# A change to a kernel

A Trainium2 kernel in raw Bass. Each change is traced through the code before it is run; then its result is given, and at the end why.

## The inputs

From the reference program:

~~~python
D_MODEL = 1024
BATCH = 1
SEQ = 512
DEPTH = 2
CHUNK = 64
EPS = 1e-6
N_EVEN = (DEPTH + 1) // 2
N_ODD = DEPTH // 2
A_WIDTH = 512
A_BLOCKS = 8
A_BLOCK = A_WIDTH // A_BLOCKS
CONV_WIDTH = 4
RG_C = 8.0
B_HEADS = 8
B_HEAD_DIM = 64
B_WIDTH = B_HEADS * B_HEAD_DIM
LEFT_CHUNKS = 8
BAND = LEFT_CHUNKS + 1
REL_CLIP = 256
AB_IN = 2 * A_WIDTH + 3 * B_WIDTH
AB_MIX = A_WIDTH + B_WIDTH
C_HEADS = 8
C_DK = 128
C_DV = 128
C_WIDTH = C_HEADS * C_DK
C_IN = 2 * C_HEADS * C_DK + 2 * C_HEADS * C_DV
N_GROUPS = 4
EXPERTS_PER_GROUP = 8
N_EXPERTS = N_GROUPS * EXPERTS_PER_GROUP
TOP_K = 2
D_EXPERT = 512
MOE_BLOCK = 128
kernel_name = "hybrid_rglru_chunkattn_hgrn2_hmoe"
_drawn_inputs = setup_inputs
def setup_inputs(seed: int = 0) -> dict:
    key = jax.random.key(seed)
    ks = jax.random.split(key, 24)
    def nrm(k, shape, scale):
        return jax.random.normal(k, shape, jnp.float32) * scale
    u = jax.random.uniform(ks[11], (N_EVEN, A_WIDTH), jnp.float32, minval=0.9, maxval=0.999)
    log_a = jnp.log(u) / RG_C
    rg_lambda = log_a - jnp.log(-jnp.expm1(log_a))
    return {
        "x": nrm(ks[0], (BATCH, SEQ, D_MODEL), 1.0),
        "norm_mix_g": 1.0 + nrm(ks[1], (DEPTH, D_MODEL), 0.02),
        "norm_ffn_g": 1.0 + nrm(ks[2], (DEPTH, D_MODEL), 0.02),
        "norm_final_g": 1.0 + nrm(ks[3], (D_MODEL,), 0.02),
        "ab_w_in": nrm(ks[4], (N_EVEN, D_MODEL, AB_IN), D_MODEL ** -0.5),
        "ab_conv_w": nrm(ks[5], (N_EVEN, CONV_WIDTH, A_WIDTH), CONV_WIDTH ** -0.5),
        "ab_conv_b": nrm(ks[6], (N_EVEN, A_WIDTH), 0.01),
        "rg_w_a": nrm(ks[7], (N_EVEN, A_BLOCKS, A_BLOCK, A_BLOCK), A_BLOCK ** -0.5),
        "rg_b_a": nrm(ks[8], (N_EVEN, A_WIDTH), 0.01),
        "rg_w_x": nrm(ks[9], (N_EVEN, A_BLOCKS, A_BLOCK, A_BLOCK), A_BLOCK ** -0.5),
        "rg_b_x": nrm(ks[10], (N_EVEN, A_WIDTH), 0.01),
        "rg_lambda": rg_lambda,
        "attn_rel_bias": nrm(ks[12], (N_EVEN, B_HEADS, 2 * REL_CLIP + 1), 0.1),
        "ab_w_out": nrm(ks[13], (N_EVEN, AB_MIX, D_MODEL), AB_MIX ** -0.5),
        "c_w_in": nrm(ks[14], (N_ODD, D_MODEL, C_IN), D_MODEL ** -0.5),
        "c_lb_logits": nrm(ks[15], (N_ODD + 1, C_WIDTH), 0.5),
        "c_norm_g": 1.0 + nrm(ks[16], (N_ODD, C_HEADS * C_DV), 0.02),
        "c_w_out": nrm(ks[17], (N_ODD, C_HEADS * C_DV, D_MODEL), (C_HEADS * C_DV) ** -0.5),
        "moe_router_group": nrm(ks[18], (DEPTH, D_MODEL, N_GROUPS), D_MODEL ** -0.5),
        "moe_router_expert": nrm(ks[19], (DEPTH, D_MODEL, N_EXPERTS), D_MODEL ** -0.5),
        "moe_w_gate": nrm(ks[20], (DEPTH, N_EXPERTS, D_MODEL, D_EXPERT), D_MODEL ** -0.5),
        "moe_w_up": nrm(ks[21], (DEPTH, N_EXPERTS, D_MODEL, D_EXPERT), D_MODEL ** -0.5),
        "moe_w_down": nrm(ks[22], (DEPTH, N_EXPERTS, D_EXPERT, D_MODEL), D_EXPERT ** -0.5),
    }
def setup_inputs(seed=0):
    import zlib
    import numpy as np
    out = dict(_drawn_inputs(seed))
    spreads = {}
    factors = {'norm_final_g': 8.991, 'rg_b_a': 22.563, 'rg_b_x': 5.039, 'c_norm_g': 3.296}
    for name, (base, spread) in spreads.items():
        noise = np.random.default_rng([zlib.crc32(name.encode()), seed]).standard_normal(out[name].shape)
        drawn = base * np.exp(spread * noise) if base else spread * noise
        out[name] = __import__('jax').numpy.asarray(drawn.astype(out[name].dtype))
    for name, factor in factors.items():
        out[name] = (out[name] * factor).astype(out[name].dtype)
    return out
~~~

## The kernel

This version passes the check below. Parts that the changes do not touch are left out, as marked.

~~~python
from contextlib import ExitStack
import numpy as np
import concourse.bass as bass
from concourse import mybir
ALU = mybir.AluOpType
ACT = mybir.ActivationFunctionType
AX = mybir.AxisListType
F32 = mybir.dt.float32
U32 = mybir.dt.uint32
I32 = mybir.dt.int32
P = 128
D = 1024
T = 512
NT = T // P
NC = D // P
# ... lines 16 to 22 left out
NG, NPG = 4, 8
NE = NG * NPG
F = 512
FC = F // P
CAP = 64
BLOCKS = T // CAP
PICK = 4
OFF = float(1 << 20)
SLOTS, SLOT = 9, 8 * 512
# ... lines 32 to 44 left out
        self.eng, self.sem, self.base, self.n = eng, sem, 0, 0
# ... lines 46 to 49 left out
def trunk(nc, x, cols, final_g, ab_w_in, rg_w_a, rg_w_x, bias_rev, ab_w_out, c_w_in, c_w_out, router,
          w_gate, w_up, w_down, out):
    with ExitStack() as ctx:
        def sb(name, shape, dt=F32):
            return ctx.enter_context(nc.sbuf_tensor("sb_" + name, shape, dt))
        def sem(name):
            return ctx.enter_context(nc.semaphore(name))
# ... lines 57 to 69 left out
        eps_t = sb("eps_t", [P, 1])
        warm = sb("warm", [P, 1])
        ss = sb("ss", [P, 5, NT])
        std = sb("std", [P, 5, NT])
        rstd = sb("rstd", [P, 5, NT])
        ring = sb("ring", [P, SLOTS, SLOT])
# ... lines 76 to 91 left out
        y_d = [nc.dram_tensor(f"expert_rows{l}", [2 * T, D], F32).ap() for l in range(2)]
        bias_d = nc.dram_tensor("bias_rows", [HEADS_B, 640], F32).ap()
        ps = [ctx.enter_context(nc.psum_tensor(f"ps{b}", [P, 512], F32)) for b in range(8)]
        at, o = {}, 0
# ... lines 96 to 100 left out
        def carve(base, sizes):
            views, pos = {}, 0
            for name, shape in sizes:
                n = int(np.prod(shape))
                v = base[:, pos:pos + n]
                if len(shape) == 2:
                    v = v.rearrange("p (a b) -> p a b", a=shape[0])
                elif len(shape) == 3:
                    v = v.rearrange("p (a b c) -> p a b c", a=shape[0], b=shape[1])
                views[name] = v
                pos += n
            assert pos <= base.shape[1], (pos, base.shape)
            return views
        def slots(first, count):
            return ring[:, first:first + count, :].rearrange("p a b -> p (a b)")
        def natural(row):
            return row.rearrange("p (c q) -> p q c", c=NC)
        def chunked(row, c=NC):
            return row.rearrange("p (q c) -> p c q", c=c)
        def half_row(row, nb):
            return row.rearrange("p (c q) -> p c q", c=NC)[:, :, nb * 64:(nb + 1) * 64]
        low, high = work[:, 0:NC * T], work[:, NC * T:]
        xT = low.rearrange("p (c t) -> p c t", c=NC)
        xh = ring[:, 8, :].rearrange("p (t d) -> p t d", t=NT)
        xs = ring[:, 5, :].rearrange("p (t d) -> p t d", t=NT)
        m0 = carve(slots(6, 2), [("q", (4, T)), ("k", (4, T)), ("strip", (2, T)), ("s", (3, T)), ("wa", (4, P)),
                                 ("wx", (4, P)), ("mx", (32,)), ("nmx", (32,)), ("sum", (32,)), ("rs", (32,))])
        m0.update(carve(slots(3, 3), [("ga", (4, T)), ("xc", (4, T)), ("r", (4, T)), ("i", (4, T)), ("a", (4, T)),
                                      ("v", (4, T))]))
# ... lines 130 to 132 left out
        m1 = carve(slots(6, 2), [("q", (2, T)), ("kk", (2, T)), ("b", (2, T)), ("v", (2, T)), ("sg", (2, T)),
                                 ("e", (2, T)), ("qk", (2, T)), ("attn", (2, T))])
        m1.update(carve(high, [("f", (T,)), ("eb", (T,)), ("qe", (2, T)), ("dl", (3, P)), ("kh", (3, P)),
                               ("st", (2, 3 * P)), ("sq", (T,)), ("rs", (T,))]))
        m1.update(carve(slots(8, 1), [("y", (8, T))]))
        hx = carve(low, [("hT", (NC, P)), ("junk", (D,)), ("sel", (NT, PICK * CAP)), ("M0", (NT, NE)), ("M1", (NT, NE)),
                         ("M", (NT, NE)), ("S", (NT, NE)), ("em", (NE,)), ("key", (NE,)), ("g4", (NG,)),
                         ("pen", (NG,))])
        me = carve(low, [("xgT", (2, NC, PICK * CAP))])
# ... lines 142 to 148 stand in the diff
        ring_in = [sem(f"ring_in{s}") for s in range(SLOTS)]
        x_in = [sem(f"x_in{t}") for t in range(NT)]
        vec_in, diag_in, router_in, final_in = (sem(n) for n in ("vec_in", "diag_in", "router_in", "final_in"))
        rtab_in, rtab_full, rtab_out, strip_ready = (sem(n) for n in ("rtab_in", "rtab_full", "rtab_out",
                                                                      "strip_ready"))
        strip_in = [sem(f"strip_in{j}") for j in range(2)]
        made, dve_made, diag_zero, eps_made = (sem(n) for n in ("made", "dve_made", "diag_zero", "eps_made"))
        dve_step, pool_step = sem("dve_step"), sem("pool_step")
        lam_in, lam_exp, cl_ready, lb_in, lb_exp = (sem(n) for n in ("lam_in", "lam_exp", "cl_ready", "lb_in",
                                                                     "lb_exp"))
        ss_ready, std_ready, rstd_ready, xh_ready, h_ready = (sem(n) for n in ("ss_ready", "std_ready", "rstd_ready",
                                                                               "xh_ready", "h_ready"))
        out_ready, out_stored = sem("out_ready"), sem("out_stored")
        h_made = sem("h_made")
        xc_ready, rg_x, rg_a, rg_t, rg_m2, rg_m, gelu_in, gelu_t, ya_ready = (
            sem(n) for n in ("xc_ready", "rg_x", "rg_a", "rg_t", "rg_m2", "rg_m", "gelu_in", "gelu_t", "ya_ready"))
        score_max, prob_exp, prob_ready = sem("score_max"), sem("prob_exp"), sem("prob_ready")
        (f_ready, kk_ready, lf_ready, b_ready, sgg_ready, e_sub, e_exp, qk_ready, eb_ready, dl_sub, dl_exp, qe_ready,
         kh_ready, osq_ready, rs_ready, y_ready) = (
            sem(n) for n in ("f_ready", "kk_ready", "lf_ready", "b_ready", "sgg_ready", "e_sub", "e_exp", "qk_ready",
                             "eb_ready", "dl_sub", "dl_exp", "qe_ready", "kh_ready", "osq_ready", "rs_ready",
                             "y_ready"))
        (route_in, route_exp, one_hot, sel_ready, slots_hot, table_ready, flag_ready, router_scaled) = (
            sem(n) for n in ("route_in", "route_exp", "one_hot", "sel_ready", "slots_hot", "table_ready",
                             "flag_ready", "router_scaled"))
        ov_done = sem("more_done")
        moving = sem("moving")
        turning = sem("turning")
        silu_ready, half_out = sem("silu_ready"), sem("half_out")
        scattered = [sem(f"scattered{j}") for j in range(2)]
        yrow_in = [sem(f"yrow_in{t}") for t in range(NT)]
        rsum_ready, act_step = sem("rsum_ready"), sem("act_step")
        ov = [{k: sem(f"more{l}_{k}") for k in ("w", "pe", "dve", "act", "idx", "sel", "scatter", "tab", "tabpe",
# ... lines 182 to 185 left out
        def moe_bank(l, k):
            return (FIRST[l] + k) % 8
# ... lines 188 to 244 left out
        def wait_full(eng, job):
            b, n = bk.jobs[job]
            eng.wait_ge(filled[b], n + 1)
        def wait_drained(eng, job):
            b, n = bk.jobs[job]
            eng.wait_ge(drained[b], n + 1)
        def drains(ins, job):
            ins.then_inc(drained[bk.jobs[job][0]], 1)
        def bank(job):
            return ps[bk.jobs[job][0]]
        loads = [0] * SLOTS
        w0_in, w1_in, e_in = [], [], []
        def place(lst, s):
            loads[s] += 1
            lst.append((s, loads[s]))
        for i in range(7):
            place(w0_in, i % 3)
# ... lines 262 to 268 stand in the diff
                    place(e_in[-1], s)
        def by_partition(w):
# ... lines 271 to 276 stand in the diff
            for t in range(NT):
                sp.dma_start(xs[:, t, :], x[0, t * P:(t + 1) * P, :]).then_inc(x_in[t], 16)
            sp.dma_start(vec[:], cols).then_inc(vec_in, 16)
            def w0_load(i):
                s, _ = w0_in[i]
                src = ab_w_in[0][:, i * 512:(i + 1) * 512] if i < 5 else \
                    ab_w_out[0][:, (i - 5) * 512:(i - 4) * 512]
                sp.dma_start(wblock(s, NC), src.rearrange("(c p) n -> p c n", p=P)).then_inc(ring_in[s], 16)
            w0_load(0)
            w0_load(1)
            sp.wait_ge(diag_zero, 2)
            for dst, src in ((m0["wa"], rg_w_a), (m0["wx"], rg_w_x)):
                for par in range(2):
                    sp.dma_start(dst[64 * par:64 * par + 64, :, 64 * par:64 * par + 64],
                                 src[0, par::2].rearrange("n c d -> c n d")).then_inc(diag_in, 16)
            w0_load(2)
            sp.dma_start(m0["rtab"][0:HEADS_B, 255:639], bias_rev[:, 0:384]).then_inc(rtab_in, 16)
            sp.wait_ge(rtab_full, 2)
            sp.dma_start(bias_d, m0["rtab"][0:HEADS_B, :]).then_inc(rtab_out, 16)
            sp.wait_ge(rtab_out, 16)
            def strip(hd):
                if hd >= 2:
                    wait_drained(sp, ("S", 4 * (hd - 2) + 3))
# ... lines 300 to 304 left out
            row = 2 * NC * (NG + NE)
            width, ffn_at = cols.shape[1], 2 * NC
            for a in range(NC):
                part = slice(16 * a, 16 * a + 16)
                for l in range(2):
                    sp.dma_start(rt[part, l, :, :], bass.AP(
                        tensor=router.tensor, offset=(l * NC + a) * (NG + NE),
                        ap=[[NC * row, 16], [row, NC], [1, NG + NE]])).then_inc(router_in, 16)
# ... lines 313 to 316 left out
            for i in range(3, 7):
                wait_full(sp, last_of[i - 3])
# ... lines 319 to 321 left out
            def weight_load(l, e, part):
                w, (s, _) = (w_gate, w_up, w_down)[part], e_in[l * NE + e][part]
                sp.dma_start(ring[:, s, :], by_partition(w[l, e:e + 1])).then_inc(ring_in[s], 16)
            def moe_loads(l):
                if l == 0:
                    sp.wait_ge(ya_ready, 1)
# ... lines 328 to 343 stand in the diff
                    weight_load(l, e, 0)
                    weight_load(l, e, 1)
                    wait_full(sp, ("dn", l, e - 3))
                    weight_load(l, e, 2)
            def more_loads(l):
                sp.wait_ge(flag_ready, l + 1)
                more = sp.value_load(flag[0:1, l:l + 1], min_val=0, max_val=1)
                o = ov[l]
                with sp.If(more > 0):
                    with sp.Fori(0, NE) as e:
                        srcs = [by_partition(w[l, bass.ds(e, 1)]) for w in (w_gate, w_up, w_down)]
                        sp.wait_ge(o["pe"], e * (4 * (BLOCKS - 1)) + 1)
                        for s in range(3):
                            sp.dma_start(ring[:, s, :], srcs[s]).then_inc(o["w"], 16)
                    sp.wait_ge(o["pe"], NE * 4 * (BLOCKS - 1) + 1)
            moe_loads(0)
# ... lines 360 to 367 stand in the diff
                    sp.dma_start(ring[:, s, :], c_w_in[i]).then_inc(ring_in[s], 16)
                else:
                    nb = i - HEADS_C
                    sp.dma_start(wblock(s, NC), c_w_out[0][:, nb * 512:(nb + 1) * 512]
                                 .rearrange("(c p) n -> p c n", p=P)).then_inc(ring_in[s], 16)
                if i == 3:
                    sp.wait_ge(h_ready, 2 * NT)
                    for part in range(3):
# ... lines 376 to 381 stand in the diff
            sp.wait_ge(out_stored, 16 * NT)
        @block.tensor
        def _(pe):
            def opens(job):
                b, n = bk.jobs[job]
                if n > 0:
                    pe.wait_ge(drained[b], n)
                return ps[b]
            def fills(ins, job):
                ins.then_inc(filled[bk.jobs[job][0]], 1)
            def turn_rows(n, tiles=range(NT)):
                for t in tiles:
                    pe.wait_ge(xh_ready, n // 2 * NT + t + 1)
# ... lines 395 to 401 left out
            def xT_ready(n, tiles=range(NT)):
                for t in tiles:
                    for half in range(2):
                        wait_drained(pe, ("xt", n, t, half))
# ... lines 406 to 436 left out
            def h_cols(t, c):
                return h[:, t, c * P:(c + 1) * P]
# ... lines 439 to 448 left out
            def logits(l, t):
                if t == 0:
                    pe.wait_ge(router_scaled, 2)
                for half in range(2):
                    wait_drained(pe, ("xt", 2 * l + 1, t, half))
# ... lines 454 to 458 left out
            def positions(l, t):
# ... lines 460 to 464 left out
                fills(mm, ("pos", l, t))
            def pick_first(l, t, cs=range(NC)):
                pe.wait_ge(sel_ready, (l * (NE // PICK + 3)) + t + 1)
                for c in cs:
                    if t == 0 and c % 2 == 0:
                        opens(("pick", l, 0, c // 2))
                    dst = bank(("pick", l, 0, c // 2))
                    mm = nc.tensor.matmul(dst[:, (c % 2) * 256:(c % 2) * 256 + PICK * CAP], h_cols(t, c),
                                          hx["sel"][:, t, :], start=(t == 0 and c % 2 == 0),
# ... lines 474 to 488 stand in the diff
                w = wblock(s, NC)
                for m in range(4):
                    job = (name, m)
                    dst = opens(job)
                    for c in range(NC):
                        if name == "v":
                            a, b = xT[:, c, m * P:(m + 1) * P], w[:, c, :]
                        else:
                            a, b = w[:, c, m * P:(m + 1) * P], xT[:, c, :]
# ... lines 498 to 591 left out
                    mm = nc.tensor.matmul(dst[0:CAP, 0:NE], me["A"][:, i // NT, i % NT, :],
                                          me["B"][:, i // NT, i % NT, :], start=(i == 0), stop=(i == 2 * NT - 1))
                fills(mm, ("tab", l))
            def expert(l, e):
# ... lines 596 to 600 left out
                if e == 0:
                    for b in range(4):
                        wait_drained(pe, ("pick", l, 0, b))
                        mm = gate_up(l, three, 0, 0, (2 * b, 2 * b + 1))
                else:
                    if q == 0:
                        for b in range(4):
                            wait_drained(pe, ("pick", l, g, b))
                    mm = gate_up(l, three, g % 2, q)
                fills(mm, ("gu", l, e))
# ... lines 611 to 621 stand in the diff
                opens(("dn", l, e))
                fills(down(l, three), ("dn", l, e))
            def more_blocks(l):
                pe.wait_ge(flag_ready, l + 1)
                more = pe.value_load(flag[0:1, l:l + 1], min_val=0, max_val=1)
                o, per_e = ov[l], BLOCKS - 1
                with pe.If(more > 0):
                    wait_drained(pe, ("dn", l, NE - 1))
# ... lines 630 to 633 left out
                            mm = nc.tensor.matmul(ps[moe_bank(l, 6)][0:CAP, 0:NE], me["A"][:, i // NT, i % NT, :],
                                                  me["B"][:, i // NT, i % NT, :], start=(i == 0), stop=(i == 2 * NT - 1))
                        mm.then_inc(o["tabpe"], 1)
                    with pe.Fori(0, NE) as e:
                        with pe.Fori(0, per_e) as b:
                            n = e * per_e + b
                            pe.wait_ge(o["w"], e * 48 + 48)
                            pe.wait_ge(o["sel"], n + 1)
# ... lines 642 to 742 left out
            for c in range(HEADS_C - 1):
                out_part(1, w1_in[9], m1["y"], 0, 1, c)
            pe.wait_ge(y_ready, HEADS_C)
            out_proj(1, w1_in[8:10], m1["y"], ([HEADS_C - 1] * NT, [HEADS_C - 1, 0, 0, 0]))
            moe(1)
        @block.scalar
        def _(act):
            A = nc.scalar.activation
            def square(n, t, src, dst):
                A(dst, src, ACT.Square, accum_out=ss[:, n, t:t + 1]).then_inc(ss_ready, 1)
# ... lines 753 to 775 stand in the diff
            def copy_raw(l, t):
                job = ("xt", 2 * l + 1, t, 1)
                wait_full(act, job)
                drains(A(hx["hT"][:, 4:8, :], bank(job)[:].rearrange("p (c t) -> p c t", c=4), ACT.Copy), job)
            def mixer_end(l):
                n = 2 * l + 1
                A(warm[:], eps_t[:], ACT.Sqrt).then_inc(act_step, 1)
                for t in range(NT):
# ... lines 784 to 786 left out
                        wait_drained(act, ("out", l, t, nb))
                    if t > 0:
                        act.wait_ge(ss_ready, n * NT + t)
# ... lines 790 to 796 stand in the diff
            A(lbt[:, 2:4, :], lbt[:, 0:2, :], ACT.Exp).then_inc(lb_exp, 1)
            for m in range(4):
                wait_full(act, ("xa", m))
                drains(A(m0["xa"][:, m, 3:3 + T], bank(("xa", m))[:], ACT.Copy), ("xa", m))
            for m in range(4):
                wait_full(act, ("ga", m))
                drains(A(m0["ga"][:, m, :], bank(("ga", m))[:], ACT.Copy), ("ga", m))
            for m in range(4):
                for name, dst, b in (("ra", "r", "b_a"), ("ix", "i", "b_x")):
                    wait_full(act, (name, m))
                    drains(A(m0[dst][:, m, :], bank((name, m))[:], ACT.Sigmoid, bias=at[b][:, m:m + 1]), (name, m))
            act.wait_ge(h_made, NT)
            act.wait_ge(cl_ready, 2)
            for m in range(4):
                wait_drained(act, ("ra", m))
                A(m0["a"][:, m, :], m0["r"][:, m, :], ACT.Exp, scale=cl[:, 0, m:m + 1]).then_inc(rg_a, 1)
            act.wait_ge(rg_a, 4)
            for m in range(4):
                A(m0["r"][:, m, :], m0["r"][:, m, :], ACT.Tanh, scale=cl[:, 1, m:m + 1]).then_inc(rg_t, 1)
            act.wait_ge(gelu_in, 1)
            A(m0["xa"][:, :, 0:T], m0["xa"][:, :, 0:T], ACT.Tanh, scale=GELU_B).then_inc(gelu_t, 1)
            for m in range(4):
                wait_full(act, ("k", m))
                drains(A(m0["k"][:, m, :], bank(("k", m))[:], ACT.Copy), ("k", m))
            act.wait_ge(rg_m2, 1)
            A(m0["xc"], m0["xc"], ACT.Sqrt).then_inc(rg_m, 1)
            for m in range(4):
                wait_full(act, ("v", m))
                drains(A(m0["v"][:, m, :], bank(("v", m))[:], ACT.Copy), ("v", m))
            for n in range(NA + 1):
# ... lines 827 to 831 left out
                if n >= 1:
                    q = n - 1
                    N = (q % NT + 1) * P
                    wait_full(act, ("T", q))
                    if q >= 2:
                        wait_full(act, ("O", q - 2))
                    drains(A(m0["pt"][:, q % 2, 0:N], bank(("T", q))[:, 0:N], ACT.Copy), ("T", q))
            def act_expert(l, e):
# ... lines 840 to 842 left out
                A(me["silu"][64:128, :], ps[moe_bank(l, 7)][0:CAP, :], ACT.Silu).then_inc(silu_ready, 1)
                wait_full(act, ("dn", l, e))
                if e >= 2:
                    act.wait_ge(scattered[e % 2], 16 * (l * (NE // 2) + e // 2))
                A(half_row(me["rows"][0:CAP, e % 2, :], 0), chunked(ps[moe_bank(l, 5)][0:CAP, :]), ACT.Copy
                  ).then_inc(half_out, 1)
            def more_blocks(l):
# ... lines 850 to 852 left out
                with act.If(more > 0):
                    with act.Fori(0, NE * (BLOCKS - 1)) as n:
                        act.wait_ge(o["pe"], n * 4 + 3)
                        A(me["silu"][64:128, :], ps[moe_bank(l, 7)][0:CAP, :], ACT.Silu).then_inc(o["act"], 1)
                        act.wait_ge(o["pe"], n * 4 + 5)
                        A(half_row(me["rows"][0:CAP, 0, :], 0), chunked(ps[moe_bank(l, 5)][0:CAP, :]), ACT.Copy
                          ).then_inc(o["act"], 1)
            def moe(l):
                mixer_end(l)
                for e in range(NE):
                    act_expert(l, e)
                    if e == 2:
# ... lines 865 to 881 stand in the diff
            for H in range(HEADS_C + 2):
                new, G, O = H < HEADS_C, H - 1, H - 2
                core, outp = 0 <= G < HEADS_C, O >= 0
                if core:
# ... lines 886 to 894 left out
                if new:
# ... lines 896 to 899 left out
                    drains(A(m1["f"], bank(("c", H, 0))[:], ACT.Sigmoid), ("c", H, 0))
                if outp:
# ... lines 902 to 904 left out
                    A(m1["sq"], bank(("o", O))[:], ACT.Square).then_inc(osq_ready, 1)
# ... lines 906 to 913 left out
                if outp:
# ... lines 915 to 917 left out
                    drains(A(m1["rs"], bank(("osum", O))[:], ACT.Ln, bias=eps_t[:, 0:1], scale=1.0 / P), ("osum", O))
                    wait_drained(act, ("osum", O))
                    A(m1["rs"], m1["rs"], ACT.Exp, scale=-0.5).then_inc(rs_ready, 1)
                if core:
# ... lines 922 to 924 left out
                    drains(A(m1["kh"].rearrange("p a b -> p (a b)"), bank(("khT", G))[:, 0:3 * P], ACT.Copy), ("khT", G))
                    exp_level(G, 5)
                    exp_level(G, 6)
                if new:
                    wait_full(act, ("c", H, 2))
                    drains(A(m1["v"][:, H % 2, :], bank(("c", H, 2))[:], ACT.Copy), ("c", H, 2))
                if core:
                    exp_level(G, 7)
                if new:
# ... lines 934 to 938 left out
                    drains(A(m1["q"][:, H % 2, :], bank(("c", H, 1))[:], ACT.Silu), ("c", H, 1))
                    wait_full(act, ("c", H, 3))
                    drains(A(m1["sg"][:, H % 2, :], bank(("c", H, 3))[:], ACT.Silu), ("c", H, 3))
# ... lines 942 to 944 left out
        def _(pool):
            g = nc.gpsimd
            st = Steps(pool, pool_step)
            g.memset(eps_t[:], EPS).then_inc(eps_made, 1)
            st.then(g.memset(ident[:], 0.0))
            g.affine_select(out=ident[:], in_=ident[:], compare_op=ALU.not_equal, fill=1.0, base=0,
# ... lines 951 to 959 stand in the diff
            g.iota(iota[:], [[1, CAP]], base=1, channel_multiplier=0, allow_small_or_imprecise_dtypes=True
                   ).then_inc(made, 1)
            g.iota(gkey[:], [[-1, NG]], base=NG, channel_multiplier=0, allow_small_or_imprecise_dtypes=True
# ... lines 963 to 965 left out
            g.iota(tokval[:], [[T, 2], [P, NT]], base=1, channel_multiplier=1,
# ... lines 967 to 969 left out
            for L in range(1, LEVELS + 1):
# ... lines 971 to 978 left out
                ins = g.affine_select(out=w, in_=w, compare_op=ALU.is_gt, fill=0.0, base=m,
                                      pattern=[[2 * m, nb], [0, m]], channel_multiplier=-1)
                if L < LEVELS:
# ... lines 982 to 987 stand in the diff
                                            in_=me["rows"][0:CAP, j, :], in_offset=None,
                                            bounds_check=2 * T - 1, oob_is_err=False)
            def moe(l):
                pool.wait_ge(table_ready, l + 1)
                for e in range(NE):
                    wait_drained(pool, ("dn", l, e))
                    scatter_rows(l, e % 2, ri[:, e:e + 1]).then_inc(scattered[e % 2], 16)
                for j in range(2):
                    pool.wait_ge(scattered[j], 16 * (l + 1) * (NE // 2))
                more_blocks(l)
                pool.sem_inc(ov_done, 1)
# ... lines 999 to 1032 left out
            for H in range(HEADS_C + 1):
# ... lines 1034 to 1055 left out
                    for L in (5, 6, 7):
                        mix_level(G, L)
                if new:
                    wait_drained(pool, ("c", H, 3))
# ... lines 1060 to 1065 stand in the diff
            st = Steps(dve, dve_step)
            def norm_col(n, t):
                dve.wait_ge(std_ready, n * NT + t + 1)
# ... lines 1069 to 1075 stand in the diff
                    job = ("xt", n, t, half)
                    c0 = (n // 2) * NC + half * 4
                    wait_full(dve, job)
                    drains(v.tensor_tensor(xT[:, half * 4:half * 4 + 4, t * P:(t + 1) * P],
                                           bank(job)[:].rearrange("p (c t) -> p c t", c=4),
                                           gain[:, c0:c0 + 4].unsqueeze(2).broadcast_to([P, 4, P]), ALU.mult), job)
            def add_out(l, nb, t):
# ... lines 1083 to 1085 left out
                drains(v.tensor_tensor(hh, chunked(bank(job)[:]), hh, ALU.add), job)
            def copy_raw(l, t):
                job = ("xt", 2 * l + 1, t, 0)
                wait_full(dve, job)
                drains(v.tensor_copy(hx["hT"][:, 0:4, :], bank(job)[:].rearrange("p (c t) -> p c t", c=4)), job)
            def choose(l, t):
# ... lines 1092 to 1105 left out
                drains(v.tensor_scalar(ex[:, t, 0:NG], lg, col(0), None, ALU.subtract), job)
# ... lines 1107 to 1127 left out
            def place_tile(l, t):
# ... lines 1129 to 1134 left out
                for e in range(PICK):
                    ins = select(l, t, e, hx["sel"][:, t, e * CAP:(e + 1) * CAP])
# ... lines 1137 to 1189 left out
            for m in range(4):
# ... lines 1191 to 1194 left out
                for j in (1, 2, 3):
                    ins = v.scalar_tensor_tensor(out=xc, in0=m0["xa"][:, m, j:j + T], scalar=taps[j], in1=xc,
# ... lines 1197 to 1276 left out
            def selections(l, g):
                for t in range(NT):
                    for q in range(PICK):
                        ins = select(l, t, g * PICK + q, me["sel"][:, t, q * CAP:(q + 1) * CAP])
                ins.then_inc(sel_ready, 1)
            def slot_lists(l):
# ... lines 1283 to 1288 left out
                for k in range(2):
                    ins = v.tensor_tensor(me["A"][:, k, :, :], iota[:].unsqueeze(1).broadcast_to([P, NT, CAP]),
                                          place1[:, k, :].unsqueeze(2).broadcast_to([P, NT, CAP]), ALU.is_equal)
                ins.then_inc(slots_hot, 1)
            def row_table(l):
# ... lines 1294 to 1298 left out
                drains(v.tensor_copy(tab[:, 0, :], bank(job)[0:CAP, 0:NE]), job)
# ... lines 1300 to 1304 left out
                v.tensor_tensor(ex, ex, rstd[:, 2 * l + 1, :].unsqueeze(2).broadcast_to([P, NT, 5]), ALU.mult
                                ).then_inc(route_in, 1)
            def gate_values(l):
                dve.wait_ge(route_exp, l + 1)
                st.then(v.tensor_reduce(top[:, 0, :], ex[:, :, 0:NG], AX.X, ALU.add))
                st.then(v.tensor_scalar(top[:, 1, :], ex[:, :, NG], 1.0, None, ALU.add))
                st.then(v.tensor_tensor(top[:, 0, :], top[:, 0, :], top[:, 1, :], ALU.mult))
                st.then(v.reciprocal(gates[:, 0, :], top[:, 0, :]))
                st.then(v.tensor_tensor(gates[:, 1, :], gates[:, 0, :], ex[:, :, NG], ALU.mult))
            def hidden_rows(l):
                by_q = lambda a: a.rearrange("p (q c) -> p q c", c=FC)
                return v.tensor_tensor(me["hrow"][0:CAP, :].rearrange("p (c q) -> p q c", c=FC),
                                       by_q(me["silu"][64:128, :]), by_q(ps[moe_bank(l, 7)][64:128, :]), ALU.mult)
            def dve_expert(l, e):
                g, q = e // PICK, e % PICK
                dve.wait_ge(silu_ready, l * NE + e + 1)
                if e > 0:
                    wait_full(dve, ("ht", l, e - 1))
                drains(hidden_rows(l), ("gu", l, e))
                wait_full(dve, ("ht", l, e))
                if e > 0:
                    wait_full(dve, ("dn", l, e - 1))
                drains(v.tensor_copy(me["hT"], ps[moe_bank(l, 4)][:, 0:FC * CAP]), ("ht", l, e))
                if e < NE - PICK:
# ... lines 1329 to 1336 left out
                if e >= 2:
                    dve.wait_ge(scattered[e % 2], 16 * (l * (NE // 2) + e // 2))
                drains(v.tensor_copy(half_row(me["rows"][0:CAP, e % 2, :], 1), chunked(ps[moe_bank(l, 5)][64:128, :])),
# ... lines 1340 to 1342 left out
            def more_blocks(l):
# ... lines 1344 to 1347 left out
                with dve.If(more > 0):
                    dve.wait_ge(o["pe"], 1)
                    for j in range(2):
                        dve.wait_ge(scattered[j], 16 * (l + 1) * (NE // 2))
                    tab = me["tab"][0:CAP, :, :]
                    with dve.Fori(0, per_e) as b:
# ... lines 1354 to 1356 left out
                        for k in range(2):
                            ins = v.tensor_tensor(me["A"][:, k, :, :], iota[:].unsqueeze(1).broadcast_to([P, NT, CAP]),
                                                  place1[:, k, :].unsqueeze(2).broadcast_to([P, NT, CAP]),
                                                  ALU.is_equal)
                        ins.then_inc(o["tab"], 1)
# ... lines 1362 to 1368 left out
                    with dve.Fori(0, NE) as e:
                        for b in range(per_e):
# ... lines 1371 to 1375 left out
                            for t in range(NT):
                                ins = v.tensor_scalar(me["sel"][:, t, 0:CAP], iota[:], slot_col[:, t:t + 1],
                                                      rstd[:, 2 * l + 1, t:t + 1], ALU.is_equal, ALU.mult)
                            ins.then_inc(o["sel"], 1)
                            dve.wait_ge(o["pe"], n * 4 + 2)
                            v.tensor_tensor(me["xgT"][:, 0, :, 0:CAP],
                                            ps[moe_bank(l, 0)][:].rearrange("p (c s) -> p c s", c=NC),
                                            fg[:, l, :].unsqueeze(2).broadcast_to([P, NC, CAP]), ALU.mult
                                            ).then_inc(o["dve"], 1)
                            dve.wait_ge(o["act"], n * 2 + 1)
                            hidden_rows(l).then_inc(o["dve"], 1)
                            dve.wait_ge(o["pe"], n * 4 + 4)
                            v.tensor_copy(me["hT"], ps[moe_bank(l, 4)][:, 0:FC * CAP]).then_inc(o["dve"], 1)
                            dve.wait_ge(o["act"], n * 2 + 2)
# ... lines 1390 to 1407 stand in the diff
                selections(l, 1)
# ... lines 1409 to 1424 stand in the diff
            st.then(v.tensor_tensor(lb[:], lbt[:, 2, :], lbt[:, 0, :], ALU.mult))
            st.then(v.tensor_scalar(oml[:], lb[:], -1.0, 1.0, ALU.mult, ALU.add))
            moe(0)
            def sub_level(G, L):
                m = P >> L
                nb = T // (2 * m)
# ... lines 1431 to 1440 left out
            def take_level(G, L):
                job = ("lev", G, L)
                src = bank(job)[:].rearrange("p (a b) -> p a b", a=NT)
                dst = m1["attn"][:, G % 2, :].rearrange("p (a b) -> p a b", a=NT)
                wait_full(dve, job)
                if L == 0:
                    if G >= 2:
                        wait_full(dve, ("o", G - 2))
                    drains(v.tensor_tensor(dst, src, ident[:].unsqueeze(1).broadcast_to([P, NT, P]), ALU.mult), job)
                else:
                    wait_drained(dve, ("lev", G, L - 1))
                    drains(v.copy_predicated(dst, masks[:, L - 1, :].bitcast(U32).unsqueeze(1).broadcast_to([P, NT, P]), src), job)
            for H in range(HEADS_C + 2):
# ... lines 1454 to 1484 left out
                if core:
# ... lines 1486 to 1494 left out
                    stt, src = m1["st"][:, G % 2, :], bank(job)
# ... lines 1496 to 1542 left out
~~~

## The check

Each version is built for the chip and then run in the instruction-level simulator with its race detector on. The run must end, and the outputs must be finite and agree with the reference within bounds. A version can fail by a data race, a semaphore race, a deadlock, NaN or inf, wrong values, a read of memory that it has not written, or a refusal by the build. The simulator fills memory that was never written with NaN and refuses most reads of bytes that still belong to an earlier tile.

## Change 1, to the kernel above

~~~diff
--- before.py
+++ after.py
@@ -142,7 +142,7 @@
         me.update(carve(high, [("sel", (NT, PICK * CAP)), ("rows", (2, D)), ("hT", (FC * CAP,)), ("silu", (F,)),
                                ("hrow", (F,)), ("tab", (3, NE)), ("B", (2, NT, NE))]))
         me.update(carve(high[:, NT * PICK * CAP + D:], [("A", (2, NT, CAP)), ("spread", (NT, NE))]))
-        me.update(carve(high, [("fin_g", (D,))]))
+        fin_g = ring[:, 5, 0:D]
         yrows = slots(3, 2).rearrange("p (a d) -> p a d", d=D)
         filled = [sem(f"filled{b}") for b in range(8)]
         drained = [sem(f"drained{b}") for b in range(8)]
@@ -262,7 +262,7 @@
         for l in range(2):
             if l == 1:
                 for i in range(HEADS_C + 2):
-                    place(w1_in, i % 3)
+                    place(w1_in, (0, 2, 1)[i % 3])
             for e in range(NE):
                 e_in.append([])
                 for s in EXPERT_SLOTS[e % 3]:
@@ -271,6 +271,17 @@
             return w.rearrange("a (p c) n -> (a p) (c n)", p=P)
         def wblock(s, n):
             return ring[:, s, :].rearrange("p (c n) -> p c n", c=n)
+        def final_rows(ops, t):
+            by_q = lambda a: a.rearrange("p (q c) -> p q c", c=NC)
+            return ops.scalar_tensor_tensor(out=by_q(xh[:, t, :]), in0=natural(h[:, t, :]), scalar=rstd[:, 4, t:t + 1],
+                                            in1=by_q(fin_g), op0=ALU.mult, op1=ALU.mult)
+        def rows_back(eng, l, tiles):
+            for j in range(2):
+                eng.wait_ge(scattered[j], 16 * (l + 1) * (NE // 2))
+            eng.wait_ge(ov_done, l + 1)
+            back = y_d[l].rearrange("(k t p) d -> t p k d", k=2, t=NT)
+            for t in tiles:
+                eng.dma_start(yrows[:, 2 * t:2 * t + 2, :], back[t]).then_inc(yrow_in[t], 16)
         block = ctx.enter_context(nc.Block())
         @block.sync
         def _(sp):
@@ -328,16 +339,19 @@
                     wait_full(sp, ("O", NA - 1))
                     for e, part in ((0, 0), (0, 1), (0, 2), (1, 0), (1, 1), (1, 2), (2, 2)):
                         weight_load(l, e, part)
+                    for part in range(2):
+                        wait_full(sp, ("out", l, NT - 1, part))
+                        weight_load(l, 2, part)
                 else:
                     wait_full(sp, ("c", HEADS_C - 1, 3))
-                    weight_load(l, 1, 2)
+                    weight_load(l, 2, 0)
                     sp.wait_ge(y_ready, HEADS_C)
                     weight_load(l, 1, 0)
                     weight_load(l, 1, 1)
-                for part in range(2):
-                    wait_full(sp, ("out", l, NT - 1, part))
-                    weight_load(l, 2, part)
-                if l == 1:
+                    wait_full(sp, ("out", l, NT - 1, 0))
+                    weight_load(l, 1, 2)
+                    wait_full(sp, ("out", l, NT - 1, 1))
+                    weight_load(l, 2, 1)
                     weight_load(l, 2, 2)
                 for e in range(3, NE):
                     wait_full(sp, ("gu", l, e - 3))
@@ -360,8 +374,9 @@
             more_loads(0)
             wait_full(sp, ("gu", 0, NE - 3))
             for i, (s, _) in enumerate(w1_in):
-                if i == 1:
-                    wait_full(sp, ("dn", 0, NE - 1))
+                if i == 2:
+                    rows_back(sp, 0, (1, 3))
+                    sp.wait_ge(yrow_in[NT - 1], 16)
                 if i >= 3:
                     wait_full(sp, ("c", i - 3, 3))
                 if i < HEADS_C:
@@ -376,6 +391,9 @@
                         weight_load(1, 0, part)
             moe_loads(1)
             more_loads(1)
+            wait_full(sp, ("dn", 1, NE - 2))
+            sp.dma_start(fin_g, final_g[None, :].broadcast_to([P, D])).then_inc(final_in, 16)
+            rows_back(sp, 1, (1, 3))
             for t in range(NT):
                 sp.wait_ge(out_ready, t + 1)
                 sp.dma_start(out[0, t * P:(t + 1) * P, :], xh[:, t, :]).then_inc(out_stored, 16)
@@ -474,15 +492,17 @@
                                           stop=(t == NT - 1 and c % 2 == 1))
                     if t == NT - 1 and c % 2 == 1:
                         fills(mm, ("pick", l, 0, c // 2))
-            def pick(l, g, b):
+            def pick(l, g, b, steps):
                 job = ("pick", l, g, b)
-                pe.wait_ge(sel_ready, (l * (NE // PICK + 3)) + 3 + g + 1)
-                dst = opens(job)
-                for c in (2 * b, 2 * b + 1):
-                    for t in range(NT):
-                        mm = nc.tensor.matmul(dst[:, (c % 2) * 256:(c % 2) * 256 + PICK * CAP], h_cols(t, c),
-                                              me["sel"][:, t, :], start=(t == 0), stop=(t == NT - 1))
-                fills(mm, job)
+                if steps[0] == 0:
+                    pe.wait_ge(sel_ready, (l * (NE // PICK + 3)) + 3 + g + 1)
+                    opens(job)
+                for i in steps:
+                    c, t = 2 * b + i // NT, i % NT
+                    mm = nc.tensor.matmul(bank(job)[:, (c % 2) * 256:(c % 2) * 256 + PICK * CAP], h_cols(t, c),
+                                          me["sel"][:, t, :], start=(i == 0), stop=(i == 2 * NT - 1))
+                if steps[-1] == 2 * NT - 1:
+                    fills(mm, job)
             def proj0(i, name):
                 s, k = w0_in[i]
                 pe.wait_ge(ring_in[s], 16 * k)
@@ -611,11 +631,13 @@
                 if e == 1:
                     slot_table(l)
                 if e < NE - PICK:
-                    pick(l, g + 1, q)
+                    pick(l, g + 1, q, range(0, 5))
                 wait_drained(pe, ("gu", l, e))
                 opens(("ht", l, e))
                 pe.sem_inc(turning, 1)
                 fills(turn_hidden(l), ("ht", l, e))
+                if e < NE - PICK:
+                    pick(l, g + 1, q, range(5, 8))
                 s, k = e_in[l * NE + e][2]
                 pe.wait_ge(ring_in[s], 16 * k)
                 wait_drained(pe, ("ht", l, e))
@@ -753,23 +775,28 @@
                 act.wait_ge(ss_ready, n * NT + t + 1)
                 A(std[:, n, t:t + 1], ss[:, n, t:t + 1], ACT.Sqrt, bias=eps_t[:, 0:1], scale=1.0 / D
                   ).then_inc(std_ready, 1)
-            def norm(n):
-                if n > 0:
-                    A(warm[:], eps_t[:], ACT.Sqrt).then_inc(act_step, 1)
+            def norm_x():
                 for t in range(NT):
-                    if n == 0:
-                        act.wait_ge(x_in[t], 16)
-                    else:
-                        act.wait_ge(h_ready, (n // 2 - 1) * 2 * NT + 2 * t + 2)
-                    if n == 0 and t == 0:
+                    act.wait_ge(x_in[t], 16)
+                    if t == 0:
                         act.wait_ge(eps_made, 1)
-                    square(n, t, xs[:, t, :] if n == 0 else h[:, t, :], xh[:, t, :])
-                    if n > 0:
-                        act.wait_ge(rstd_ready, n * NT + t + 1)
-                        A(xh[:, t, :].rearrange("p (q c) -> p q c", c=NC), natural(h[:, t, :]), ACT.Copy,
-                          scale=rstd[:, n, t:t + 1]).then_inc(xh_ready, 1)
+                    square(0, t, xs[:, t, :], xh[:, t, :])
+            def norm_mid():
+                for t in range(NT):
+                    act.wait_ge(h_ready, 2 * t + 2)
+                    square(2, t, h[:, t, :], xh[:, t, :])
+                    if t >= 2:
+                        take_turned(2, t - 2)
+            def take_turned(n, t):
+                for half in range(2):
+                    job = ("xt", n, t, half)
+                    wait_full(act, job)
+                    for c in range(4):
+                        k = half * 4 + c
+                        ins = A(xT[:, k, t * P:(t + 1) * P], bank(job)[:, c * P:(c + 1) * P], ACT.Copy,
+                                scale=at["mix_g"][:, (n // 2) * NC + k:(n // 2) * NC + k + 1])
+                    drains(ins, job)
             def final_norm():
-                A(warm[:], eps_t[:], ACT.Sqrt).then_inc(act_step, 1)
                 for t in range(NT):
                     act.wait_ge(h_ready, 2 * NT + 2 * t + 2)
                     square(4, t, h[:, t, :], xh[:, t, :])
@@ -790,7 +817,7 @@
                     square(n, t, h[:, t, :], hx["junk"])
                 copy_raw(l, NT - 1)
                 A(warm[:], eps_t[:], ACT.Silu).then_inc(act_step, 1)
-            norm(0)
+            norm_x()
             act.wait_ge(lam_in, 1)
             A(lamt[:, 1, :], lamt[:, 0, :], ACT.Exp, scale=-1.0).then_inc(lam_exp, 1)
             act.wait_ge(lb_in, 2)
@@ -865,17 +892,10 @@
                         act.wait_ge(route_in, l + 1)
                         A(ex, ex, ACT.Exp).then_inc(route_exp, 1)
                 more_blocks(l)
-                for j in range(2):
-                    act.wait_ge(scattered[j], 16 * (l + 1) * (NE // 2))
-                act.wait_ge(ov_done, l + 1)
-                if l == 1:
-                    act.dma_start(me["fin_g"], final_g[None, :].broadcast_to([P, D])).then_inc(final_in, 16)
-                for t in range(NT):
-                    for k in range(2):
-                        act.dma_start(yrows[:, 2 * t + k, :], y_d[l][k * T + t * P:k * T + (t + 1) * P, :]
-                                      ).then_inc(yrow_in[t], 16)
+                A(warm[:], eps_t[:], ACT.Sqrt).then_inc(act_step, 1)
+                rows_back(act, l, (0, 2))
             moe(0)
-            norm(2)
+            norm_mid()
             def exp_level(G, L):
                 act.wait_ge(e_sub, G * LEVELS + L)
                 A(m1["e"][:, L % 2, :], m1["e"][:, L % 2, :], ACT.Exp).then_inc(e_exp, 1)
@@ -951,9 +971,6 @@
                             pattern=[[-1, P]], channel_multiplier=1).then_inc(made, 1)
             g.memset(m0["wa"], 0.0).then_inc(diag_zero, 1)
             g.memset(m0["wx"], 0.0).then_inc(diag_zero, 1)
-            for t in range(NT):
-                pool.wait_ge(x_in[t], 16)
-                g.tensor_copy(h[:, t, :].rearrange("p (c q) -> p c q", c=NC), chunked(xs[:, t, :])).then_inc(h_made, 1)
             st.then(g.memset(ones[:], 1.0))
             g.affine_select(out=tri[:], in_=ones[:], compare_op=ALU.is_gt, fill=0.0, base=0,
                             pattern=[[1, P]], channel_multiplier=-1).then_inc(made, 1)
@@ -982,6 +999,9 @@
                     st.then(ins)
                 else:
                     ins.then_inc(made, 1)
+            for t in range(NT):
+                pool.wait_ge(x_in[t], 16)
+                g.tensor_copy(h[:, t, :].rearrange("p (c q) -> p c q", c=NC), chunked(xs[:, t, :])).then_inc(h_made, 1)
             def scatter_rows(l, j, idx):
                 pool.sem_inc(moving, 1)
                 return g.indirect_dma_start(out=y_d[l], out_offset=bass.IndirectOffsetOnAxis(ap=idx, axis=0),
@@ -1060,6 +1080,10 @@
                     g.tensor_scalar(m1["sg"][:, H % 2, :], m1["sg"][:, H % 2, :], at["norm_g"][:, H:H + 1], None,
                                     ALU.mult).then_inc(sgg_ready, 1)
             moe(1)
+            for t in range(2):
+                pool.wait_ge(rstd_ready, 4 * NT + t + 1)
+                pool.wait_ge(final_in, 16)
+                final_rows(g, t).then_inc(out_ready, 1)
         @block.vector
         def _(dve):
             v = nc.vector
@@ -1069,7 +1093,10 @@
                 v.reciprocal(rstd[:, n, t:t + 1], std[:, n, t:t + 1]).then_inc(rstd_ready, 1)
             def norm_rows(n, t):
                 dve.wait_ge(rstd_ready, n * NT + t + 1)
-                v.tensor_scalar(xh[:, t, :], xs[:, t, :], rstd[:, n, t:t + 1], None, ALU.mult).then_inc(xh_ready, 1)
+                src, dst = xs[:, t, :], xh[:, t, :]
+                if n == 2:
+                    src, dst = natural(h[:, t, :]), dst.rearrange("p (q c) -> p q c", c=NC)
+                v.tensor_scalar(dst, src, rstd[:, n, t:t + 1], None, ALU.mult).then_inc(xh_ready, 1)
             def turned_rows(n, t):
                 gain = at["mix_g"]
                 for half in range(2):
@@ -1390,18 +1417,11 @@
                             v.tensor_copy(half_row(me["rows"][0:CAP, 0, :], 1),
                                           chunked(ps[moe_bank(l, 5)][64:128, :])).then_inc(o["dve"], 1)
             def combine(l, t):
-                dve.wait_ge(yrow_in[t], 32 * (l + 1))
+                dve.wait_ge(yrow_in[t], 16 * (l + 1))
                 for k in range(2):
                     v.scalar_tensor_tensor(out=h[:, t, :], in0=yrows[:, 2 * t + k, :], scalar=gates[:, k, t:t + 1],
                                            in1=h[:, t, :], op0=ALU.mult, op1=ALU.add).then_inc(h_ready, 1)
                     dve.wait_ge(h_ready, l * 2 * NT + 2 * t + k + 1)
-            def final(t):
-                norm_col(4, t)
-                dve.wait_ge(rstd_ready, 4 * NT + t + 1)
-                dve.wait_ge(final_in, 16)
-                by_q = lambda a: a.rearrange("p (q c) -> p q c", c=NC)
-                v.scalar_tensor_tensor(out=by_q(xh[:, t, :]), in0=natural(h[:, t, :]), scalar=rstd[:, 4, t:t + 1],
-                                       in1=by_q(me["fin_g"]), op0=ALU.mult, op1=ALU.mult).then_inc(out_ready, 1)
             def moe(l):
                 for b in range(4):
                     take_pick(l, 0, b)
@@ -1409,16 +1429,26 @@
                 for e in range(NE):
                     dve_expert(l, e)
                 more_blocks(l)
-                for t in range(NT + 2):
-                    if t < NT:
-                        combine(l, t)
-                    if 1 <= t <= NT:
-                        if l == 0:
-                            norm_col(2, t - 1)
-                        else:
-                            final(t - 1)
-                    if t >= 2 and l == 0:
-                        turned_rows(2, t - 2)
+                if l == 0:
+                    combine(0, 0)
+                    for t in range(1, NT):
+                        combine(0, t)
+                        norm_col(2, t - 1)
+                        norm_rows(2, t - 1)
+                    norm_col(2, NT - 1)
+                    norm_rows(2, NT - 1)
+                    for t in range(2, NT):
+                        turned_rows(2, t)
+                else:
+                    combine(1, 0)
+                    for t in range(1, NT):
+                        combine(1, t)
+                        norm_col(4, t - 1)
+                    norm_col(4, NT - 1)
+                    for t in range(2, NT):
+                        dve.wait_ge(rstd_ready, 4 * NT + t + 1)
+                        dve.wait_ge(final_in, 16)
+                        final_rows(v, t).then_inc(out_ready, 1)
             dve.wait_ge(lb_exp, 1)
             st.then(v.tensor_tensor(lbt[:, 0, :], lbt[:, 2, :], lbt[:, 3, :], ALU.add))
             st.then(v.reciprocal(lbt[:, 0, :], lbt[:, 0, :]))
~~~

### Trace

1. The diff, in order.
 - `fin_g` moves from `high` to `ring[:, 5, 0:D]`.
 - `w1_in` places blocks in slots 0, 2, 1 rather than 0, 1, 2.
 - New `final_rows` and `rows_back`, the latter with one DMA per tile on `yrow_in[t]`.
 - `moe_loads`: the tail of weight loads is reordered for l=1.
 - SP at i==2: `rows_back` for tiles 1 and 3, plus a wait on `yrow_in[3]`. At the end come the `fin_g` load and `rows_back(sp, 1, (1, 3))`.
 - PE: `pick` is split into steps 0–4 and 5–7 around `turn_hidden`.
 - ACT: `norm` becomes `norm_x`, `norm_mid` and `take_turned`. The Sqrt warm-up moves before `rows_back(act, l, (0, 2))`.
 - Pool: the copies into `h` move after the masks, and final rows 0 and 1 are added with `out_ready`.
 - DVE: it scales the rows of n=2, turns tiles 2 and 3 only, waits for 16 per layer on `yrow_in`, and makes final rows 2 and 3 with `out_ready`.

2. Slots of the new order. `w1_in[7]`, `[8]`, `[9]` use slots 2, 1, 0. The old code loaded `weight_load(1, 1, 2)` after block 7 (old slot 1), and (2,0), (2,1) after blocks 8 and 9 (old slots 2, 0). That gives expert 1 part 2 slot 1, expert 2 part 0 slot 2, and expert 2 part 1 slot 0. Now (2,0) follows `("c", 7, 3)`, which frees slot 2. (1,2) follows `("out", 1, 3, 0)`, which frees slot 1, and (2,1) follows `("out", 1, 3, 1)`, which frees slot 0. The order matches.

3. Start of layer 1. Blocks 0 and 1 go to slots 0 and 2 after `wait_full(sp, ("gu", 0, NE - 3))`. Expert 29 has 29 % 3 = 2, so its gate and up weights are in slots 2 and 0 and are finished. Block 2 goes to slot 1, which held expert 31's down weights. `rows_back` first waits for all scatters, which follow dn 31. Closed.

4. Row loads. `back[t]` is [128, 2, 1024], as is `yrows[:, 2 * t:2 * t + 2, :]`. Each `yrow_in[t]` gets 16 per layer from one engine: SP for 1 and 3, ACT for 0 and 2. `combine` waits for 16, then 32. The two scatter waits are 256 for l=0 and 512 for l=1, with `ov_done` at 1 and 2. Slots 3 and 4 are free once all experts have been scattered. No shared counter here.

5. `fin_g` in slot 5: who else uses those bytes late? Expert 30 (30 % 3 = 0) belongs to the class of expert 0, whose parts l=1 loads at i==3 once h is ready, outside slots 0–2. `("dn", 1, 30)` lies after every matmul of experts up to 30, and expert 31 has the class of expert 1. `EXPERT_SLOTS` is left out, but the wait fits if slot 5 is of class 0. The overflow path loads only slots 0, 1, 2. Readers wait `final_in` 16.

6. Split pick, b=0: i=0..3 are c=0, i=4..7 are c=1. The start at i=0 clears the bank's written bits, so i=4, without start, overwrites columns 256..511 and i=5..7 add to them. The PSUM page of the Trainium skill states this rule. Can the pause for `("gu", l, e)` deadlock? The drain of gu needs silu and earlier ht and dn jobs, not this pick. The pick is filled before PE waits for the ht drain. Closed.

7. `norm_mid`, layer 0. At t=0 and 1, ACT squares tiles after `h_ready` 2 and 4. At t=2 it needs 6, squares, then takes `("xt", 2, 0, half)`. DVE does combine 0, combine 1, norm 0, combine 2, norm 1, combine 3, norm 2, so `xh_ready` 5 comes without needing `take_turned`. ACT then squares tile 3 and takes tile 1, and DVE turns 2 and 3. The square's scratch write of `xh[:, t]` precedes DVE's write through `ss_ready`, `std_ready`, `rstd_ready`. The `drained` increment sits on the last of four copies on an in-order engine. No cycle is seen.

8. Moved `h` copies. Pool now reads `xs` (slot 5) after the masks. `m0["a"]` starts at 8192 in slots 3–5, so in slot 5, and ACT holds it with `act.wait_ge(h_made, NT)`. The printed mask code needs none of the copies. Closed on the printed lines.

9. Pool operand check for `final_rows(g, t)`: all operands are SBUF (`h`, `rstd`, slot 5, slot 8), so the PSUM ban does not apply. The Trainium skill does not say whether this opcode exists there.

10. Now `out_ready`. Pool runs `final_rows(g, t).then_inc(out_ready, 1)` for t=0, 1. DVE runs `final_rows(v, t).then_inc(out_ready, 1)` for t=2, 3. SP runs `sp.wait_ge(out_ready, t + 1)` and stores `xh[:, t, :]`. In the old code DVE alone incremented, in tile order, so value k meant tiles 0..k-1. Does anything now order the two producers?
 - Pool's tile 0 needs `rstd_ready` 17 and `final_in`; its tile 1 needs 18.
 - DVE's tile 2 needs `rstd_ready` 19 and `final_in` 16. DVE gets there after combine 3 and `norm_col(4, 3)`, none of which waits for Pool's final rows.
 - Pool never waits for DVE's final rows.
So both sets are concurrent. The wait for 1 can be met by Pool tile 0 or DVE tile 2, and the wait for 2 by Pool 0 and 1, DVE 2 and 3, or one of each. Likewise 3 can be Pool 0 with DVE 2 and 3, with tile 1 unfinished when SP stores tile 2, and `wait_ge(out_ready, 2)` may pass with tile 1 unwritten.

11. Does another wait close it? Before the loop SP waits for dn 30, the scatters and `ov_done`, all earlier than the final rows. Between the stores only `out_ready` stands. ACT's `square(4, t)` precedes both producers and says nothing of their finish. It stays open. Only 4 orders all four stores, and only the last wait asks for 4.

12. Timing: Pool usually starts tile 0 while DVE still combines later tiles, so values may well come out right. That is luck of timing, while the unordered increments on one counter hold on every schedule. The consequence, SP reading `xh[:, 0, :]` or `xh[:, 1, :]` unordered with Pool's write, is the same defect seen as a data race. The root and the first thing met is the wait that different increments can meet. The other places close or rest on left-out lines. The forecast is a semaphore race on `out_ready`, with a data race on `xh` as second choice.

Verdict before the run: it fails with a semaphore race (chance of passing: 4 in 100).

### Result

The version was refused by the build.

~~~text
ValueError: I-8091: Engine Pool is invalid for TensorScalarPtr instruction. Must be DVE. A scalar_tensor_tensor runs only on the Vector engine (DVE), and the compiler refuses the program. Use nc.vector.scalar_tensor_tensor
  line 1570, in kernel: trunk(nc, *args, out)
  line 964, in trunk: @block.gpsimd
  line 1086, in _: final_rows(g, t).then_inc(out_ready, 1)
  line 276, in final_rows: return ops.scalar_tensor_tensor(out=by_q(xh[:, t, :]), in0=natural(h[:, t, :]), scalar=rstd[:, 4, t:t + 1],
~~~

## Trying a fix

The build refuses `final_rows(g, t)` at line 1086: the helper emits `scalar_tensor_tensor`, built as a TensorScalarPtr instruction that Pool may not run. Step 9 checked only the operands' memories. The change set this off by adding the Pool call for tiles 0 and 1; DVE's call is legal. A repair can supply Pool's two products, `h` by `rstd` and then by `fin_g`, as two instructions with a completion wait or an explicit drain between them. The kernel already has Pool run `tensor_scalar` with a column scalar on `m1["sg"]`. Moving all rows to DVE would undo the split. The refusal stopped the build before step 10's fault: Pool and DVE both increment `out_ready`, unordered. The patch therefore gives Pool its own semaphore, and SP waits on the counter of the tile's producer.

~~~diff
--- before.py
+++ after.py
@@ -160,4 +160,5 @@
                                                                                "xh_ready", "h_ready"))
         out_ready, out_stored = sem("out_ready"), sem("out_stored")
+        final_made = sem("final_made")
         h_made = sem("h_made")
         xc_ready, rg_x, rg_a, rg_t, rg_m2, rg_m, gelu_in, gelu_t, ya_ready = (
@@ -396,5 +397,8 @@
             rows_back(sp, 1, (1, 3))
             for t in range(NT):
-                sp.wait_ge(out_ready, t + 1)
+                if t < 2:
+                    sp.wait_ge(final_made, 2 * t + 2)
+                else:
+                    sp.wait_ge(out_ready, t - 1)
                 sp.dma_start(out[0, t * P:(t + 1) * P, :], xh[:, t, :]).then_inc(out_stored, 16)
             sp.wait_ge(out_stored, 16 * NT)
@@ -1084,5 +1088,9 @@
                 pool.wait_ge(rstd_ready, 4 * NT + t + 1)
                 pool.wait_ge(final_in, 16)
-                final_rows(g, t).then_inc(out_ready, 1)
+                g.tensor_scalar(xh[:, t, :].rearrange("p (q c) -> p q c", c=NC), natural(h[:, t, :]),
+                                rstd[:, 4, t:t + 1], None, ALU.mult).then_inc(final_made, 1)
+                pool.wait_ge(final_made, 2 * t + 1)
+                g.tensor_tensor(xh[:, t, :], xh[:, t, :], fin_g, ALU.mult).then_inc(final_made, 1)
+                pool.wait_ge(final_made, 2 * t + 2)
         @block.vector
         def _(dve):
~~~

Pool's four increments are ordered by its own waits, so `final_made` at 2 and 4 proves tiles 0 and 1 finished. DVE alone now raises `out_ready`, to 1 and 2 for tiles 2 and 3. The product order is unchanged, and the second multiply sees both rows in natural order. New risks are one more semaphore and Pool's strided read of `h`. The larger risk is a fault in the reordered loads or the moved copies that rests on left-out lines. Chance of passing: 80 in 100.

The patched version passed the check.

The run confirms that the build accepts Pool's `tensor_scalar` and `tensor_tensor` pair and that the check passes; the patched version was not run on a chip. The patch cures the fault and keeps Pool's share of the final rows, giving up the single fused instruction there. Pool's own wait for 4 on `final_made` orders nothing after it in Pool's block; SP's wait for 4 is the one that orders the store of tile 1. No run tested the split of `out_ready` alone.

## Why change 1 failed

The message gives the rule that decides the case: a `scalar_tensor_tensor` runs only on the Vector engine. The refusal depends on the engine and the instruction, so no slot, shape or semaphore value enters into it. Before the change these lines were protected because `final(t)` kept the work in the vector block.

On a chip. The build refuses this version, so no program exists and nothing reaches a chip.

The trace in hindsight. Step 9 went wrong. It checked that every operand of `final_rows(g, t)` is in SBUF, raised the question whether the opcode exists on Pool, and moved on without an answer. The printed code gave a warning: every printed `scalar_tensor_tensor` of the kernel before the change belongs to the vector block, while Pool's printed scaling uses `g.tensor_scalar`. That is a hint; the rule itself is the message's.

Step 12 called the semaphore race "the first thing met", yet a build refusal comes before any simulated wait.

The second fault, in step 10, follows from the code but was not run. With two unordered producers on one `out_ready`, `sp.wait_ge(out_ready, t + 1)` does not identify a tile. The patched version does not have it: `final_made` counts Pool's instructions and `out_ready` counts the vector engine's, and SP waits on the one that belongs to the tile.

To carry over. When a change moves work to another engine through a helper that takes the engine as an argument, check for each caller that this engine accepts the instruction itself, apart from whether its operands are in memory the engine can reach. For `scalar_tensor_tensor` the message allows only the Vector engine.
